# A change to a kernel

A Trainium2 kernel in raw Bass. Each change is traced through the code before it is run; then its result is given, and at the end why.

## The inputs

From the reference program:

~~~python
D_MODEL = 1024
BATCH = 1
SEQ = 512
DEPTH = 2
CHUNK = 64
EPS = 1e-6
ROPE_THETA = 10000.0
A_WIDTH = 512
A_GROUPS = 4
A_GROUP_DIM = A_WIDTH // A_GROUPS
A_BLOCK = 128
B_HEADS = 4
B_HEAD_DIM = 128
B_WIDTH = B_HEADS * B_HEAD_DIM
IDX_HEADS = 8
IDX_DIM = 64
TOPK_MAX = 256
Q_BLOCK = 128
SPLIT_SIZES = (A_WIDTH, A_WIDTH, A_WIDTH,
               B_WIDTH, B_WIDTH, B_WIDTH, B_WIDTH,
               IDX_HEADS * IDX_DIM, IDX_DIM, IDX_HEADS,
               D_MODEL, D_MODEL)
IN_WIDTH = sum(SPLIT_SIZES)
kernel_name = "hybrid_gmlp_dsa_gated_trunk"
_drawn_inputs = setup_inputs
def setup_inputs(seed: int = 0) -> dict:
    key = jax.random.key(seed)
    ks = jax.random.split(key, 16)
    f32 = jnp.float32
    nrm = lambda k, shape, scale: jax.random.normal(k, shape, f32) * scale
    return {
        "x": jax.random.normal(ks[0], (BATCH, SEQ, D_MODEL), f32),
        "norm_g": 1.0 + nrm(ks[1], (DEPTH, D_MODEL), 0.02),
        "w_in": nrm(ks[2], (DEPTH, D_MODEL, IN_WIDTH), D_MODEL ** -0.5),
        "gate_b": nrm(ks[3], (DEPTH, 2, D_MODEL), 0.02),
        "a_ln_g": 1.0 + nrm(ks[4], (DEPTH, A_WIDTH), 0.02),
        "a_ln_b": nrm(ks[5], (DEPTH, A_WIDTH), 0.02),
        "a_ws": nrm(ks[6], (DEPTH, A_GROUPS, A_BLOCK, A_BLOCK), A_BLOCK ** -0.5),
        "a_bs": 1.0 + nrm(ks[7], (DEPTH, A_GROUPS, A_BLOCK), 0.02),
        "q_norm_g": 1.0 + nrm(ks[8], (DEPTH, B_HEAD_DIM), 0.02),
        "k_norm_g": 1.0 + nrm(ks[9], (DEPTH, B_HEAD_DIM), 0.02),
        "w_oa": nrm(ks[10], (DEPTH, A_WIDTH, D_MODEL), A_WIDTH ** -0.5),
        "w_ob": nrm(ks[11], (DEPTH, B_WIDTH, D_MODEL), B_WIDTH ** -0.5),
        "w_out": nrm(ks[12], (DEPTH, D_MODEL, D_MODEL), D_MODEL ** -0.5),
    }
def setup_inputs(seed=0):
    import zlib
    import numpy as np
    out = dict(_drawn_inputs(seed))
    spreads = {}
    factors = {'norm_g': 3.473,
     'gate_b': 8.0,
     'a_ln_g': 8.0,
     'a_ln_b': 8.0,
     'a_bs': 8.0,
     'q_norm_g': 8.0,
     'k_norm_g': 8.0}
    for name, (base, spread) in spreads.items():
        noise = np.random.default_rng([zlib.crc32(name.encode()), seed]).standard_normal(out[name].shape)
        drawn = base * np.exp(spread * noise) if base else spread * noise
        out[name] = __import__('jax').numpy.asarray(drawn.astype(out[name].dtype))
    for name, factor in factors.items():
        out[name] = (out[name] * factor).astype(out[name].dtype)
    return out
~~~

## The kernel

This version passes the check below. Parts that the changes do not touch are left out, as marked.

~~~python
from contextlib import ExitStack
import concourse.bass as bass
import numpy as np
from concourse import mybir
from concourse.alu_op_type import AluOpType as ALU
F32 = mybir.dt.float32
F32R = mybir.dt.float32r
ACT = mybir.ActivationFunctionType
AX = mybir.AxisListType
P = 128
DEPTH, SEQ, D = 2, 512, 1024
CHUNK = 64
EPS = 1e-6
ROPE_THETA = 10000.0
A_WIDTH, A_GROUPS = 512, 4
HEADS, DH = 4, 128
IH, ID = 8, 64
# ... lines 18 to 22 left out
TILES = SEQ // P
ORDER = [1, 0, 3, 2]
assert TOPK >= P
KD = D // P
W512 = 512
SMALL = ID + IH
INDEX = IH * ID + SMALL
ROT_I = (IH + 1) * ID
# ... lines 31 to 34 left out
SILU_HALF = 0.5
GROUPS = [
# ... lines 37 to 41 left out
    ("gb", "w_in", COL["gb"], 4), ("gb", "w_in", COL["gb"] + W512, 4),
# ... lines 43 to 45 left out
N_PARAMS = 5
TOKEN_MAJOR = {"iq", "k", "q", "vb", "va", "out"}
FIRST_JOB = np.cumsum([0] + [g[3] for g in GROUPS]).tolist()
# ... lines 49 to 55 stand in the diff
W_ADDS = {"s5", "s3", "s4", "a22"}
W_HOME = {"a11": (0, 0), "a12": (0, 1), "s5": (1, 0), "s6": (1, 1), "s3": (0, 0), "s4": (1, 0), "a22": (1, 1)}
SUM_BANK = {"a11": (2, 1), "a12": (7, 3), "s5": (5, 6), "s6": (5, 6), "s3": (2, 1), "s4": (2, 1), "a22": (2, 1)}
OPENS = {"a11", "a12", "s5"}
GOES_TO = {"a11": (0, 0, 1), "a12": (0, 0, 1), "s5": (1, 1, -1), "s6": (0, 1, -1), "s3": (0, 1, -1), "s4": (1, 1, -1),
           "a22": (1, 0, 1)}
HALF_K = KD // 2
# ... lines 63 to 70 stand in the diff
    jobs_of(n) for n in ("iq", "k", "q", "vb", "va", "u", "zb", "za", "ga", "oa", "gb", "ob", "out"))
PLAIN = JOB_OUT[0]
BANK_USES = [sum(n % GBANKS == b for n in range(PLAIN)) + (b > 0) for b in range(GBANKS)]
def job_of(name, pos):
    return PLAIN + 2 * PRODUCTS.index(name) + pos
# ... lines 76 to 85 left out
IDX_STEPS = [(b, h) for b in range(1, TILES) for h in range(IH)]
# ... lines 87 to 89 left out
AFTER_MIX = {JOB_ZB[3]: [0, 1], JOB_ZA[0]: [2, 3]}
ATT_STEPS = [(h, b) for b in range(TILES) for h in range(HEADS)]
_slots = list(range(JOB_ZA[2], JOB_GA[-1] + 1)) + JOB_OA[1::2] + JOB_GB
# ... lines 93 to 99 stand in the diff
              23: [(2, 1), (3, 2)], 28: [(3, 2)], 29: [(3, 1)], **{s: [(3, 1)] for s in range(32, 43)}}
class Signal:
    def __init__(self, ctx, nc, name, per_layer, seeded=True):
        self.sem, self.per = ctx.enter_context(nc.semaphore(name)), per_layer
        self.seeded = seeded
    def at(self, layer, n):
        return layer * self.per + (self.per if self.seeded else 0) + n
class Steps:
    def __init__(self, ctx, nc, name):
        self.sem, self.n, self.waited = ctx.enter_context(nc.semaphore(name)), 0, 0
    def link(self, engine, instruction):
        self.mark(instruction)
        self.join(engine)
# ... lines 113 to 123 left out
def trunk(nc, x, norm_g, w_in, gate_b, a_ln_g, a_ln_b, a_ws, a_bs, q_norm_g, k_norm_g, w_oa, w_ob, w_out,
          ident, rope_cs, out):
    ctx = ExitStack()
    with ctx:
        def sb(name, shape, dt=F32, keep=ctx):
            return keep.enter_context(nc.sbuf_tensor(name, shape, dt))
        w_hi1 = sb("w_hi1", [P, KD, W512], F32R)
        with ExitStack() as early:
            index_hi = sb("index_hi", [P, KD, INDEX], F32R, keep=early)
            s_raw = sb("s_raw", [P, KD, SMALL], keep=early)
        w_hi0 = sb("w_hi0", [P, KD, W512], F32R)
        with ExitStack() as early:
            v_a = sb("v_a", [P, TILES, A_WIDTH], keep=early)
            with ExitStack() as inner:
                u_a = sb("u_a", [P, A_GROUPS, SEQ], keep=inner)
# ... lines 139 to 145 left out
        with ExitStack() as early:
            x_sb = sb("x_sb", [P, TILES, D], keep=early)
# ... lines 148 to 150 left out
        h_hi = sb("h_hi", [P, KD, SEQ], F32R)
        h_lo = sb("h_lo", [P, KD, SEQ], F32R)
        w_lo1 = sb("w_lo1", [P, KD, W512], F32R)
        with ExitStack() as early:
            index_lo = sb("index_lo", [P, KD, INDEX], F32R, keep=early)
        w_lo0 = sb("w_lo0", [P, KD, W512], F32R)
        with ExitStack() as early:
            q_t = sb("q_t", [P, HEADS, SEQ], keep=early)
            with ExitStack() as inner:
# ... lines 160 to 169 stand in the diff
            ws_raw = sb("ws_raw", [P, A_GROUPS, P], keep=early)
            ws_t = sb("ws_t", [P, A_GROUPS, P], keep=early)
            kg_bc = sb("kg_bc", [P, DH], keep=early)
            qg_bc = sb("qg_bc", [P, DH], keep=early)
        with ExitStack() as early:
            ya_hi = sb("ya_hi", [P, A_GROUPS, SEQ], F32R, keep=early)
            ya_lo = sb("ya_lo", [P, A_GROUPS, SEQ], F32R, keep=early)
        g_b = sb("g_b", [P, KD, SEQ])
        with ExitStack() as early:
            stage = sb("stage", [P, 2, ROT_I + IH], keep=early)
# ... lines 180 to 187 stand in the diff
        score = sb("score", [P, sum(P * (b + 1) for b in range(1, TILES))])
        eye = sb("eye", [P, P])
        rope = sb("rope", [P, TILES, DH + ID])
        cq, sq, ci, si = (rope[:, :, a:b] for a, b in
                          ((0, DH // 2), (DH // 2, DH), (DH, DH + ID // 2), (DH + ID // 2, DH + ID)))
# ... lines 193 to 209 left out
        bank = [ctx.enter_context(nc.psum_tensor(f"bank{i}", [P, W512], F32)) for i in range(8)]
        def sig(name, per, seeded=True):
            return Signal(ctx, nc, name, per, seeded)
        s_x0 = [ctx.enter_context(nc.semaphore(f"x_in{t}")) for t in range(TILES)]
        s_small_in = sig("small_weights_in", 16, False)
        s_norm0 = ctx.enter_context(nc.semaphore("first_norm_in"))
        s_norm = ctx.enter_context(nc.semaphore("second_norm_in"))
# ... lines 217 to 219 left out
        s_wraw = [ctx.enter_context(nc.semaphore(f"weights_raw{i}")) for i in range(RAW)]
        s_wadd = [ctx.enter_context(nc.semaphore(f"weights_added{i}")) for i in range(RAW)]
        s_whi = sig("weights_hi", UNITS)
        s_wlo = sig("weights_lo", UNITS)
# ... lines 224 to 229 stand in the diff
        s_xt = sig("x_transposed", 2 * TILES)
        s_hhi = sig("h_hi_written", 2 * TILES)
        s_hlo = sig("h_lo_written", 2 * TILES)
        s_job = sig("job_done", NJOBS)
# ... lines 234 to 238 left out
        s_rinv = sig("heads_rstd", 2 * TILES)
        s_rot = sig("tile_rotated", 3 * TILES)
        s_rott = sig("rotated_transposed", 3 * TILES)
        s_rotc = sig("rotated_copied", 3 * TILES)
        s_ilo = sig("index_lo_written", TILES)
        s_idxp = sig("index_logits", len(IDX_STEPS))
        s_relu = sig("index_relu", len(IDX_STEPS))
        s_idx = sig("index_added", len(IDX_STEPS))
# ... lines 247 to 250 left out
        s_wsz = sig("ws_masked", 1)
        s_lnv = sig("ln_variance", 1)
        s_lnstd = sig("ln_std", 1)
        s_ln = sig("ln_applied", TILES)
        s_mix = sig("mixed", A_GROUPS)
        s_um = sig("u_times_mixed", A_GROUPS)
        s_tanh = sig("tanh_half_z", 8)
        s_zused = sig("tanh_half_z_used", 8)
        s_ya = sig("ya_ready", A_GROUPS)
        s_yahi = sig("ya_hi_written", A_GROUPS)
        s_yalo = sig("ya_lo_written", A_GROUPS)
        s_ga = sig("gate_a", KD)
        s_gb = sig("gate_b", KD)
        s_ma = sig("branch_a_gated", KD)
        s_sum = sig("branches_added", KD)
        s_mhi = sig("merged_pair_hi", KD // 2)
        s_mlo = sig("merged_pair_lo", KD // 2)
        s_bhi = sig("merged_bottom_hi", 1)
        s_blo = sig("merged_bottom_lo", 1)
        s_qk = sig("scores", len(ATT_STEPS))
        s_max = sig("score_max", len(ATT_STEPS))
        s_exp = sig("exponentials", len(ATT_STEPS))
        s_prob = sig("probs_scaled", len(ATT_STEPS))
# ... lines 274 to 276 left out
        s_yb = sig("yb_ready", TILES)
        s_ybhi = sig("yb_hi_written", HEADS)
        s_yblo = sig("yb_lo_written", HEADS)
        s_xback = sig("x_reloaded", 16, False)
        s_res = sig("residual_added", len(JOB_OUT))
        s_s5 = sig("s5_pair_made", HALF_K // 2)
        s_s5hi = sig("s5_pair_hi_written", HALF_K // 2)
        s_s5lo = sig("s5_pair_lo_written", HALF_K // 2)
        s_s6 = sig("s6_s3_made", 1)
        s_s4 = sig("s4_made", 1)
        s_shi3 = sig("s6_s3_s4_hi_written", 3)
        s_slo3 = sig("s6_s3_s4_lo_written", 3)
# ... lines 289 to 291 left out
        s_eye = ctx.enter_context(nc.semaphore("identity_in"))
        vec = Steps(ctx, nc, "vector_steps")
        act_ = Steps(ctx, nc, "scalar_steps")
        poo = Steps(ctx, nc, "gpsimd_steps")
        def seed(engine, *signals):
            for s in signals:
                engine.sem_inc(s.sem, s.per)
# ... lines 299 to 306 left out
        def slot_free(layer, g):
            if g >= 2:
                return s_job.at(layer, FIRST_JOB[g - 1])
            return s_job.at(layer, (job_of("s3", 1) + 1 if g == 0 else NJOBS) - NJOBS)
# ... lines 311 to 325 left out
        def out_home(name):
            region, upper = W_HOME[name]
            k = slice(HALF_K * upper, HALF_K * upper + HALF_K)
            return ((w_hi1, w_lo1) if region else (w_hi0, w_lo0)), k
        def home(layer, u):
            if u < OUT_U:
                g, qt = divmod(u, NQ)
# ... lines 333 to 336 left out
            used = dict(a11=FIRST_JOB[OUT_G - 1], a12=FIRST_JOB[OUT_G - 1], s5=PLAIN, s6=PLAIN, s3=job_of("a11", 1) + 1,
                        s4=job_of("s5", 1) + 1, a22=job_of("s6", 1) + 1)[name]
# ... lines 339 to 341 left out
        def top(tile, k=slice(0, HALF_K)):
            return tile[:, k, 0:SEQ // 2]
        def bottom(tile, k=slice(0, HALF_K)):
            return tile[:, k, SEQ // 2:SEQ]
        def left_operand(name):
            upper = slice(HALF_K, KD)
            return {"a11": (top(h_hi), top(h_lo)), "a12": (top(h_hi, upper), top(h_lo, upper)),
                    "a22": (bottom(h_hi, upper), bottom(h_lo, upper)), "s5": (bottom(h_hi), bottom(h_lo)),
# ... lines 350 to 363 stand in the diff
        def _(sp):
            def x_in(i):
                t = ORDER[i]
                sp.dma_start(x_sb[:, t, :], x[t * P:(t + 1) * P, :]).then_inc(s_x0[i], 16)
            x_in(0)
            for layer in range(DEPTH):
                for u in range(UNITS):
                    g, qt = divmod(u, NQ)
# ... lines 372 to 381 left out
                    else:
                        name, matrix, col, _ = GROUPS[g]
                        src = dict(w_in=w_in, w_oa=w_oa, w_ob=w_ob)[matrix][layer:layer + 1]
# ... lines 385 to 399 left out
        def _(pool):
# ... lines 401 to 404 left out
            for layer in range(DEPTH):
# ... lines 406 to 437 left out
                for n in range(2 * TILES):
# ... lines 439 to 444 left out
                    nc.gpsimd.tensor_tensor(tile, tile, g_bc[:].unsqueeze(1).to_broadcast([P, HEADS, DH]),
                                            ALU.mult).then_inc(s_xg.sem, 1)
                    pool.wait_ge(s_xg.sem, s_xg.at(layer, n + 1))
                    times_cos(TILES + n, stage[:, (TILES + n) % 2, 0:HEADS * DH], HEADS, DH, cq[:, n % TILES])
                    if n == 0:
                        pool.dma_start(stash[:, 2:4], x_sb[:, 2:4]).then_inc(s_stash2.sem, 16)
                    if n < N_PARAMS:
                        dst, src = parameters[n]
                        pool.dma_start(dst[:], src).then_inc(s_par.sem, 16)
                pool.wait_ge(s_yblo.sem, s_yblo.at(layer, HEADS))
# ... lines 455 to 468 stand in the diff
                        pool.dma_start(w_raw[:, slot], out_weights(layer, u), accum_op=ALU.add) \
                            .then_inc(s_wadd[slot], 16)
                poo.end_layer(pool)
# ... lines 472 to 478 stand in the diff
                    pe.wait_ge(s_hlo.sem, s_hlo.at(layer, 2 * (t - 1)))
                for half in range(2):
                    dst = bank[3 + 2 * (t % 2) + half]
                    for k in range(4):
                        kk = 4 * half + k
                        last = nc.tensor.transpose(dst[:, k * P:(k + 1) * P], xn[:, t % 2, kk * P:(kk + 1) * P], eye[:])
                    last.then_inc(s_xt.sem, 1)
            def transpose_rotated(layer, n):
                pe.wait_ge(s_rot.sem, s_rot.at(layer, n + 1))
                if n == 0:
                    pe.wait_ge(s_hlo.sem, s_hlo.at(layer, 2 * TILES))
# ... lines 490 to 592 left out
            def job(layer, g, j):
# ... lines 594 to 623 left out
            def index_job(layer, t):
# ... lines 625 to 631 left out
                if ORDER[t] == 0:
                    for k in range(KD):
                        if k % (KD // 2) == 0:
                            pe.wait_ge(s_hlo.sem, s_hlo.at(layer, 2 * t + k // (KD // 2) + 1))
                        if k == KD // 2 and t + 1 < TILES:
                            transpose_x(layer, t + 1)
                        last = products(bank[t % GBANKS], IH * ID, k, SMALL)
                    last.then_inc(s_job.sem, 1)
                    return
                for ks in ((range(KD // 2), range(KD // 2, KD)) if t == 0 else (range(KD),)):
# ... lines 642 to 648 stand in the diff
                        products(bank[t % GBANKS], 0, k)
                    if t == 0:
                        pe.wait_ge(s_slo.sem, s_slo.at(layer, 1))
                    pe.wait_ge(s_small.sem, s_small.at(layer, t))
                    for k in ks:
                        if t == 2 and k == KD // 2:
# ... lines 655 to 669 stand in the diff
                            out_job(layer, n)
                        else:
                            job(layer, g, j)
# ... lines 673 to 683 left out
                            mix(layer, group)
                        if n in AFTER_ATT:
# ... lines 686 to 695 stand in the diff
                sem, value = landed(layer, u)
                act.wait_ge(sem, value)
                act.wait_ge(s_job.sem, free)
                nc.scalar.activation(hi, w_raw[:, raw_slot(layer, u)], ACT.Copy).then_inc(s_whi.sem, 1)
            def merged_hi(layer, pair):
                act.wait_ge(s_sum.sem, s_sum.at(layer, 2 * pair + 2))
                k = slice(2 * pair, 2 * pair + 2)
                nc.scalar.activation(top(h_hi, k), top(g_b, k), ACT.Copy, scale=0.5).then_inc(s_mhi.sem, 1)
            def bottom_hi(layer):
                k = slice(HALF_K, KD)
                act.wait_ge(s_sum.sem, s_sum.at(layer, KD))
                nc.scalar.activation(bottom(h_hi, k), bottom(g_b, k), ACT.Copy, scale=0.5).then_inc(s_bhi.sem, 1)
# ... lines 708 to 714 stand in the diff
                    act.wait_ge(s_job.sem, s_job.at(layer, JOB_OB[-1] + 1))
                if name == "s4":
                    act.wait_ge(s_s4.sem, s_s4.at(layer, 1))
                nc.scalar.activation(left_operand(name)[0], raw_sum(name), ACT.Copy,
                                     scale=-0.5 if name == "s3" else 0.5).then_inc(s_shi3.sem, 1)
            def root(layer, dst, src, scale=1.0):
                return nc.scalar.activation(dst, src, ACT.Sqrt, bias=eps[:], scale=scale)
            def head_std(layer, n, src):
                c = HEADS * n
                for h in range(HEADS):
                    act_.mark(nc.scalar.activation(bank[7][:, h * DH:(h + 1) * DH], src[:, h * DH:(h + 1) * DH], ACT.Square,
                                                   scale=DH ** -0.5, accum_out=ms[:, c + h:c + h + 1]))
                act_.join(act)
                act_.mark(root(layer, std[:, c:c + HEADS], ms[:, c:c + HEADS]))
            def evacuate(layer, n):
                src, free = bank[n % GBANKS], s_free[n % GBANKS]
# ... lines 731 to 813 left out
            def beside(layer, n):
# ... lines 815 to 832 left out
                if n in AFTER_ATT:
# ... lines 834 to 841 left out
                    if i < len(ATT_STEPS):
                        w = P * (ATT_STEPS[i][1] + 1)
                        act.wait_ge(s_max.sem, s_max.at(layer, i + 1))
# ... lines 845 to 849 left out
                for h in SPLIT_YB.get(n, []):
                    act.wait_ge(s_yb.sem, s_yb.at(layer, TILES))
                    nc.scalar.activation(yb_hi[:, h], z_b[:, h], ACT.Copy).then_inc(s_ybhi.sem, 1)
                if n in JOB_OB:
                    d = n - JOB_OB[0]
                    if d == 0:
# ... lines 856 to 872 stand in the diff
                act.wait_ge(s_res.sem, s_res.at(layer, TILE_DONE[ORDER[t]] - len(JOB_OUT)))
                act.wait_ge(s_x0[t], 16)
                if t == 0:
                    act.wait_ge(s_max.sem, s_max.at(layer, 0))
                act_.link(act, nc.scalar.activation(score[:, 0:D], x_sb[:, ORDER[t]], ACT.Square, scale=D ** -0.5,
                                                    accum_out=ms[:, c:c + 1]))
                root(layer, std[:, c:c + 1], ms[:, c:c + 1]).then_inc(s_xstd.sem, 1)
            def h_rounded(layer, t):
                used = job_of("s3", 1) if ORDER[t] < TILES // 2 else JOB_OUT[-1]
                act.wait_ge(s_job.sem, s_job.at(layer, used + 1 - NJOBS))
                for half in range(2):
                    act.wait_ge(s_xt.sem, s_xt.at(layer, 2 * t + half + 1))
# ... lines 885 to 890 stand in the diff
                if layer == 0:
                    rounded(layer, 0)
# ... lines 893 to 908 stand in the diff
                    if AFTER_QI.get(n) == 0:
                        rotated_copied(layer, n)
# ... lines 911 to 914 left out
                    if layer + 1 < DEPTH:
                        if n == JOB_OUT[9]:
                            nc.scalar.preload_act_table(ACT.Sqrt)
# ... lines 918 to 943 stand in the diff
                (hi, lo), _ = home(layer, u)
                nc.vector.tensor_tensor(lo, w_raw[:, raw_slot(layer, u)], hi.bitcast(F32), ALU.subtract) \
                    .then_inc(s_wlo.sem, 1)
            def rotate(layer, n, dst, tile, heads, dim, sin):
                w, half = heads * dim, dim // 2
                src = tile[:, 0:w].rearrange("p (h d) -> p h d", h=heads)
# ... lines 950 to 1013 left out
            def attention_max(layer, i):
# ... lines 1015 to 1023 left out
                nc.vector.tensor_scalar(neg_max[:, i:i + 1], row_max[:, i:i + 1], -ATT_SCALE, None,
                                        ALU.mult).then_inc(s_max.sem, 1)
            def merged_lo(layer, pair):
                k = slice(2 * pair, 2 * pair + 2)
                dve.wait_ge(s_mhi.sem, s_mhi.at(layer, pair + 1))
                nc.vector.scalar_tensor_tensor(top(h_lo, k), top(g_b, k), 0.5, top(h_hi, k).bitcast(F32),
                                               ALU.mult, ALU.subtract).then_inc(s_mlo.sem, 1)
            def bottom_lo(layer):
                k = slice(HALF_K, KD)
                dve.wait_ge(s_bhi.sem, s_bhi.at(layer, 1))
# ... lines 1034 to 1058 stand in the diff
                dve.wait_ge(s_shi3.sem, s_shi3.at(layer, SUMS.index(name) + 1))
                nc.vector.scalar_tensor_tensor(lo, raw_sum(name), -0.5 if name == "s3" else 0.5, hi.bitcast(F32),
                                               ALU.mult, ALU.subtract).then_inc(s_slo3.sem, 1)
            def evacuate(layer, n):
                src, free = bank[n % GBANKS], s_free[n % GBANKS]
                if n in JOB_K or n in JOB_Q:
# ... lines 1065 to 1067 left out
                    nc.vector.reciprocal(rstd[:, c:c + HEADS], std[:, c:c + HEADS]).then_inc(s_rinv.sem, 1)
                elif n in JOB_VA:
# ... lines 1070 to 1075 left out
                    else:
                        vec.link(dve, op)
                        dve.sem_inc(s_lnv.sem, 1)
                elif n in JOB_ZB:
# ... lines 1080 to 1083 left out
                    vec.link(dve, nc.vector.scalar_tensor_tensor(z_b[:, c], t_half[:, c % 2], 1.0, src[:],
                                                                 ALU.add, ALU.mult))
                    dve.sem_inc(free.sem, 1)
                    dve.sem_inc(s_zused.sem, 1)
# ... lines 1088 to 1098 stand in the diff
                    d = n - JOB_OA[0]
                    dve.wait_ge(s_job.sem, s_job.at(layer, n + 1))
                    dve.wait_ge(s_ga.sem, s_ga.at(layer, d + 1))
                    vec.link(dve, nc.vector.scalar_tensor_tensor(g_a[:, d], g_a[:, d], 1.0, src[:], ALU.add, ALU.mult))
                    dve.sem_inc(free.sem, 1)
                    dve.sem_inc(s_ma.sem, 1)
                elif n in JOB_OB:
                    d = n - JOB_OB[0]
                    dve.wait_ge(s_job.sem, s_job.at(layer, n + 1))
                    dve.wait_ge(s_gb.sem, s_gb.at(layer, d + 1))
                    vec.link(dve, nc.vector.scalar_tensor_tensor(g_b[:, d], g_b[:, d], 1.0, src[:], ALU.add, ALU.mult))
                    dve.sem_inc(free.sem, 1)
# ... lines 1111 to 1122 stand in the diff
                    dve.wait_ge(s_job.sem, s_job.at(layer, n + 1))
                    if n == PLAIN:
                        dve.wait_ge(s_xback.sem, s_xback.at(layer, 16))
                    part = x_sb[:, t, half * W512:(half + 1) * W512]
                    b = SUM_BANK[name][pos]
                    if n - PLAIN >= 2:
                        dve.wait_ge(s_res.sem, s_res.at(layer, n - PLAIN - 1))
                    nc.vector.tensor_tensor(part, part, bank[b][:], ALU.add if sign > 0 else ALU.subtract) \
                        .then_inc(s_res.sem, 1)
                    if name == "a22":
                        dve.wait_ge(s_res.sem, s_res.at(layer, n - PLAIN + 1))
# ... lines 1134 to 1140 left out
            def beside(layer, n):
                for i in AFTER_IDX.get(n, []):
                    index_add(layer, i)
                if n == JOB_VB[0]:
                    nc.vector.memset(ws_t[CHUNK:P, :, 0:CHUNK], 0.0).then_inc(s_wsz.sem, 1)
                    dve.wait_ge(s_par.sem, s_par.at(layer, 16 * N_PARAMS))
                    nc.vector.tensor_scalar(gate_half[:], gate_raw[:], 0.5, None, ALU.mult).then_inc(s_ghalf.sem, 1)
                if n == JOB_ZB[0]:
                    dve.wait_ge(s_par.sem, s_par.at(layer, 16 * N_PARAMS))
                    dve.wait_ge(s_lnstd.sem, s_lnstd.at(layer, 1))
                    vec.link(dve, nc.vector.reciprocal(ln_rstd[:], ln_std[:]))
                for t in LN_TILES.get(n, []):
                    ln_apply(layer, t)
                for g in AFTER_MIX.get(n, []):
# ... lines 1155 to 1164 stand in the diff
                    dve.wait_ge(s_yahi.sem, s_yahi.at(layer, c + 1))
                    nc.vector.tensor_tensor(ya_lo[:, c], u_a[:, c], ya_hi[:, c].bitcast(F32), ALU.subtract) \
                        .then_inc(s_yalo.sem, 1)
                if n in AFTER_ATT:
# ... lines 1169 to 1171 left out
                    if i >= 2 and ATT_STEPS[i - 2][0] == HEADS - 1:
# ... lines 1173 to 1175 left out
                        nc.vector.scalar_tensor_tensor(y, y, SILU_HALF, bank[7][:].rearrange("p (h q) -> p h q", h=HEADS),
                                                       ALU.mult, ALU.mult).then_inc(s_yb.sem, 1)
# ... lines 1178 to 1183 left out
            def x_normalised(layer, t):
# ... lines 1185 to 1189 left out
                nc.vector.scalar_tensor_tensor(xn[:, t % 2], x_sb[:, ORDER[t]], rstd[:, c:c + 1], norm_bc[:],
                                               ALU.mult, ALU.mult).then_inc(s_xn.sem, 1)
            def h_remainder(layer, t):
                for half in range(2):
                    dve.wait_ge(s_hhi.sem, s_hhi.at(layer, 2 * t + half + 1))
                    dst = slice(4 * half, 4 * half + 4), slice(ORDER[t] * P, (ORDER[t] + 1) * P)
                    nc.vector.tensor_tensor(h_lo[:, dst[0], dst[1]],
                                            bank[3 + 2 * (t % 2) + half][:].rearrange("p (c q) -> p c q", c=4),
                                            h_hi[:, dst[0], dst[1]].bitcast(F32), ALU.subtract) \
                        .then_inc(s_hlo.sem, 1)
# ... lines 1200 to 1218 stand in the diff
                        for _ in range(count):
# ... lines 1220 to 1260 stand in the diff
                    beside(layer, n)
                    if n >= min(AFTER_ATT):
                        topk(n)
                assert all(v == ROUNDS for v in done.values())
                vec.end_layer(dve)
# ... lines 1266 to 1271 left out
def kernel(x, norm_g, w_in, gate_b, a_ln_g, a_ln_b, a_ws, a_bs, q_norm_g, k_norm_g, w_oa, w_ob, w_out):
# ... lines 1273 to 1275 left out
    norm_g = np.broadcast_to(np.asarray(norm_g)[:, None, :], (DEPTH, P, D))
# ... lines 1277 to 1287 left out
~~~

## The check

Each version is built for the chip and then run in the instruction-level simulator with its race detector on. The run must end, and the outputs must be finite and agree with the reference within bounds. A version can fail by a data race, a semaphore race, a deadlock, NaN or inf, wrong values, a read of memory that it has not written, or a refusal by the build. The simulator fills memory that was never written with NaN and refuses most reads of bytes that still belong to an earlier tile.

## Change 1, to the kernel above

~~~diff
--- before.py
+++ after.py
@@ -49,7 +49,7 @@
 NJOBS = FIRST_JOB[-1]
 NQ = 4
 RAW = 4
-WARM_UP = 20
+WARM_UP = 18
 GBANKS = 3
 PRODUCTS = ["a11", "a12", "s5", "s6", "s3", "s4", "a22"]
 W_BLOCK = {"a11": (0, 0), "a12": (1, 0), "s5": (0, 1), "s6": (1, 1), "s3": (1, 1), "s4": (0, 1), "a22": (1, 0)}
@@ -63,8 +63,7 @@
 OUT_G = len(GROUPS) - 1
 OUT_U = OUT_G * NQ
 UNITS = OUT_U + 2 * len(PRODUCTS)
-LATE_UNITS = [0, 1, 3, 4, 5, 6, 7, 8, 9, 10]
-S6_JOB, S3_JOB, S4_JOB, BOTTOM_JOB = 3, 5, 7, 8
+LATE_UNITS = dict(scalar=[-1, 0, 1, 1, 4, 5, 6, 7, 9, 9], vector=[-1, 1, 2, 3, 5, 6, 7, 8, 9, 10])
 def jobs_of(name):
     return [FIRST_JOB[g] + j for g in range(len(GROUPS)) if GROUPS[g][0] == name for j in range(GROUPS[g][3])]
 JOB_IQ, JOB_K, JOB_Q, JOB_VB, JOB_VA, JOB_U, JOB_ZB, JOB_ZA, JOB_GA, JOB_OA, JOB_GB, JOB_OB, JOB_OUT = (
@@ -93,7 +92,7 @@
 AFTER_ATT = {_slots[i]: i for i in range(len(ATT_STEPS) + 2)}
 SPLIT_YB = {JOB_GB[4]: [0, 1], JOB_GB[5]: [2], JOB_GB[6]: [3]}
 assert min(SPLIT_YB) > max(AFTER_ATT)
-X_AFTER = {2: [1], 3: [2], 4: [3]}
+X_AFTER = {2: [1], 4: [2], 5: [3]}
 ROUNDS = TOPK // 8
 TOPK_SLOTS = {10: [(1, 1)], 11: [(1, 1)], 12: [(1, 2)], 13: [(1, 2)], 14: [(1, 2)], 15: [(1, 3)], 16: [(1, 3)],
               17: [(1, 2)], 18: [(2, 3)], 19: [(2, 3)], 20: [(2, 3)], 21: [(2, 3)], 22: [(2, 3)],
@@ -160,10 +159,12 @@
                 k_t = sb("k_t", [P, HEADS, SEQ], keep=inner)
             with ExitStack() as inner:
                 xn = sb("xn", [P, 2, D], keep=inner)
+        with ExitStack() as early:
+            sb("behind_index_lo", [P, D], keep=early)
+            norm_bc = sb("norm_bc", [P, D], keep=early)
         yb_lo = sb("yb_lo", [P, HEADS, SEQ], F32R)
         yb_hi = sb("yb_hi", [P, HEADS, SEQ], F32R)
         with ExitStack() as early:
-            norm_bc = sb("norm_bc", [P, D], keep=early)
             lng_bc = sb("lng_bc", [P, A_WIDTH], keep=early)
             lnb_bc = sb("lnb_bc", [P, A_WIDTH], keep=early)
             bs_bc = sb("bs_bc", [P, A_GROUPS, P], keep=early)
@@ -180,8 +181,8 @@
             rope_a = sb("rope_a", [P, ROT_I], keep=early)
             rope_b = sb("rope_b", [P, ROT_I], keep=early)
         t_half = sb("t_half", [P, 2, SEQ])
-        silu_z = sb("silu_z", [P, SEQ])
-        um = sb("um", [P, (2 * (ROT_I + IH) + 2 * ROT_I) - 3 * SEQ])
+        silu_um = sb("silu_um", [P, (2 * (ROT_I + IH) + 2 * ROT_I) - 2 * SEQ])
+        silu_z, um = silu_um[:, 0:SEQ], silu_um[:, SEQ:2 * SEQ]
         rot = sb("rot", [P, ROT_I + ID])
         probs = sb("probs", [P, 2, SEQ])
         probs_t = sb("probs_t", [P, SEQ])
@@ -224,6 +225,7 @@
         s_shi = sig("small_weights_hi", 1)
         s_slo = sig("small_weights_lo", 1)
         s_init = ctx.enter_context(nc.semaphore("tiles_initialised"))
+        s_zero = ctx.enter_context(nc.semaphore("zero_tile_written"))
         s_ghalf = sig("gate_bias_halved", 1)
         s_xstd = sig("x_std", TILES)
         s_xn = sig("x_normalised", TILES)
@@ -350,14 +352,15 @@
                     "s6": (small_view(yb_hi, 0), small_view(yb_lo, 0)),
                     "s3": (small_view(yb_hi, 1), small_view(yb_lo, 1)),
                     "s4": (s4_hl[:, 0], s4_hl[:, 1])}[name]
-        s4_raw = t_half[:].rearrange("p a (b q) -> p (a b) q", b=2)
+        s5_s4_raw = t_half[:].rearrange("p a (b q) -> p (a b) q", b=2)
+        s3_raw = silu_um[:, 0:2 * SEQ].rearrange("p (k q) -> p k q", k=HALF_K)
         SUMS = ["s6", "s3", "s4"]
         def raw_sum(name):
-            return {"s6": top(g_b, slice(HALF_K, KD)), "s3": top(g_b), "s4": s4_raw}[name]
+            return {"s6": top(g_b, slice(HALF_K, KD)), "s3": s3_raw, "s4": s5_s4_raw}[name]
         def quarters_in(j, engine):
             g = next(i for i in range(len(GROUPS)) if FIRST_JOB[i] <= j < FIRST_JOB[i + 1])
             if g == OUT_G:
-                return [OUT_U + 4 + i for i, job in enumerate(LATE_UNITS) if job == j - PLAIN]
+                return [OUT_U + 4 + i for i, job in enumerate(LATE_UNITS[engine]) if job == j - PLAIN]
             slots = [0, 1, 2, 2] if GROUPS[g][3] == NQ else dict(scalar=[0, 1, 2, 3], vector=[1, 2, 4, 5])[engine]
             return [NQ * (g + 1) + qt for qt in range(NQ) if slots[qt] == j - FIRST_JOB[g]]
         @block.sync
@@ -455,14 +458,12 @@
                 pool.wait_ge(s_stash.sem, s_stash.at(layer, 16))
                 pool.wait_ge(s_stash2.sem, s_stash2.at(layer, 16))
                 pool.dma_start(x_sb[:], out.rearrange("(t p) d -> p t d", p=P)).then_inc(s_xback.sem, 16)
+                if layer + 1 < DEPTH:
+                    pool.dma_start(norm_bc[:], norm_g[layer + 1]).then_inc(s_norm, 16)
                 for u in range(OUT_U, UNITS):
                     if u == OUT_U + 8 and layer + 1 < DEPTH:
                         pool.wait_ge(s_sum.sem, s_sum.at(layer, KD))
                         small_weights(layer + 1)
-                    if u == UNITS - 2 and layer + 1 < DEPTH:
-                        pool.wait_ge(s_s5lo.sem, s_s5lo.at(layer, HALF_K // 2))
-                        pool.wait_ge(s_slo3.sem, s_slo3.at(layer, 2))
-                        pool.dma_start(norm_bc[:], norm_g[layer + 1]).then_inc(s_norm, 16)
                     if unit_adds(u):
                         slot = raw_slot(layer, u)
                         pool.wait_ge(s_wlo.sem, s_wlo.at(layer, u - RAW + 1))
@@ -472,7 +473,6 @@
         @block.tensor
         def _(pe):
             seed(pe, s_job, s_xt, s_rott, s_idxp, s_wst, s_mix, s_qk, s_pt, s_pv)
-            pe.wait_ge(s_eye, 16)
             def transpose_x(layer, t):
                 pe.wait_ge(s_xn.sem, s_xn.at(layer, t + 1))
                 if t >= 2:
@@ -642,7 +642,7 @@
                     for k in ks:
                         if k % (KD // 2) == 0:
                             pe.wait_ge(s_hlo.sem, s_hlo.at(layer, 2 * t + k // (KD // 2) + 1))
-                        if k == KD // 2 and t + 1 < TILES and (t or not layer):
+                        if k == KD // 2 and t + 1 < TILES:
                             transpose_x(layer, t + 1)
                         if t == 0 and k % 2 == 0:
                             pe.wait_ge(s_wlo.sem, s_wlo.at(layer, k // 2 + 1))
@@ -655,15 +655,17 @@
                             transpose_rotated(layer, 0)
                         last = products(bank[7], half, k)
                 last.then_inc(s_job.sem, 1)
+            pe.wait_ge(s_zero, 1)
             for _ in range(WARM_UP):
-                nc.tensor.transpose(bank[6][:, 0:P], eye[:], eye[:])
+                nc.tensor.matmul(bank[6][:, 0:P], probs_t[:, 0:P], probs_t[:, 0:P], start=True, stop=True)
+            pe.wait_ge(s_eye, 16)
             transpose_x(0, 0)
             for layer in range(DEPTH):
                 for g in range(len(GROUPS)):
                     for j in range(GROUPS[g][3]):
                         n = FIRST_JOB[g] + j
-                        if n >= NJOBS - 2 and layer + 1 < DEPTH:
-                            transpose_x(layer + 1, n - NJOBS + 2)
+                        if n == NJOBS - 2 and layer + 1 < DEPTH:
+                            transpose_x(layer + 1, 0)
                         if g == 0:
                             index_job(layer, j)
                         elif g == OUT_G:
@@ -686,10 +688,10 @@
                             attend(layer, AFTER_ATT[n])
         @block.scalar
         def _(act):
+            act.dma_start(eye[:], ident).then_inc(s_eye, 16)
+            act.dma_start(norm_bc[:], norm_g[0]).then_inc(s_norm0, 16)
             seed(act, s_whi, s_shi, s_xstd, s_hhi, s_small, s_stage, s_rotc, s_relu, s_va, s_u, s_wsc,
                  s_lnstd, s_tanh, s_yahi, s_ga, s_gb, s_mhi, s_exp, s_ptc, s_ybhi, s_bhi, s_s5hi, s_shi3, *s_free)
-            act.dma_start(eye[:], ident).then_inc(s_eye, 16)
-            act.dma_start(norm_bc[:], norm_g[0]).then_inc(s_norm0, 16)
             nc.scalar.preload_act_table(ACT.Sqrt)
             def rounded(layer, u):
                 (hi, _), free = home(layer, u)
@@ -708,7 +710,7 @@
             def s5_rounded(layer, pair):
                 act.wait_ge(s_s5.sem, s_s5.at(layer, pair + 1))
                 k = slice(2 * pair, 2 * pair + 2)
-                nc.scalar.activation(bottom(h_hi, k), bottom(g_b, k), ACT.Copy, scale=0.5).then_inc(s_s5hi.sem, 1)
+                nc.scalar.activation(bottom(h_hi, k), s5_s4_raw[:, k], ACT.Copy, scale=0.5).then_inc(s_s5hi.sem, 1)
             def sum_rounded(layer, name):
                 if name == "s6":
                     act.wait_ge(s_s6.sem, s_s6.at(layer, 1))
@@ -856,17 +858,18 @@
                         act.wait_ge(s_job.sem, s_job.at(layer, JOB_GB[-1] + 1))
                     if d == KD - 1:
                         s5_rounded(layer, 0)
+                        rounded(layer, OUT_U + 4)
                     if d % 2:
                         merged_hi(layer, d // 2)
                     if d == KD - 1:
                         s5_rounded(layer, 1)
-                if n == JOB_OUT[S6_JOB] - 1:
+                if n == JOB_OUT[2]:
                     sum_rounded(layer, "s6")
-                if n == JOB_OUT[S3_JOB] - 1:
+                if n == JOB_OUT[3]:
                     sum_rounded(layer, "s3")
-                if n == JOB_OUT[S4_JOB] - 1:
+                if n == JOB_OUT[7]:
                     sum_rounded(layer, "s4")
-                if n == JOB_OUT[BOTTOM_JOB] - 1:
+                if n == JOB_OUT[8]:
                     bottom_hi(layer)
             def x_std(layer, t):
                 c = 2 * TILES * HEADS + t
@@ -885,6 +888,10 @@
                     nc.scalar.activation(h_hi[:, 4 * half:4 * half + 4, ORDER[t] * P:(ORDER[t] + 1) * P],
                                          bank[3 + 2 * (t % 2) + half][:].rearrange("p (c q) -> p c q", c=4),
                                          ACT.Copy).then_inc(s_hhi.sem, 1)
+            def small_rounded(layer):
+                act.wait_ge(s_small_in.sem, s_small_in.at(layer, 16))
+                act.wait_ge(s_job.sem, slot_free(layer, 0))
+                nc.scalar.activation(index_hi[:, :, W512:INDEX], s_raw[:], ACT.Copy).then_inc(s_shi.sem, 1)
             act.wait_ge(s_init, 1)
             x_std(0, 0)
             for layer in range(DEPTH):
@@ -893,16 +900,16 @@
                     h_rounded(layer, 0)
                     rounded(layer, 1)
                     x_std(layer, 1)
-                act.wait_ge(s_small_in.sem, s_small_in.at(layer, 16))
-                nc.scalar.activation(index_hi[:, :, W512:INDEX], s_raw[:], ACT.Copy).then_inc(s_shi.sem, 1)
                 if layer == 0:
+                    small_rounded(layer)
                     rounded(layer, 2)
-                x_std(layer, 2)
-                if layer == 0:
-                    rounded(layer, 3)
+                    x_std(layer, 2)
+                rounded(layer, 3)
+                if layer:
+                    x_std(layer, 2)
                 x_std(layer, 3)
                 for n in range(NJOBS):
-                    if n + 1 < TILES and (n or not layer):
+                    if n + 1 < TILES:
                         h_rounded(layer, n + 1)
                     for u in quarters_in(n, "scalar"):
                         rounded(layer, u)
@@ -918,26 +925,26 @@
                             x_std(layer + 1, 0)
                         if n == JOB_OUT[10]:
                             x_std(layer + 1, 1)
+                        if n == JOB_OUT[11]:
                             rounded(layer + 1, 0)
-                        if n == JOB_OUT[11]:
-                            rounded(layer + 1, 1)
                         if n == JOB_OUT[12]:
                             h_rounded(layer + 1, 0)
+                            rounded(layer + 1, 1)
+                        if n == JOB_OUT[13]:
+                            small_rounded(layer + 1)
                             rounded(layer + 1, 2)
-                        if n == JOB_OUT[13]:
-                            h_rounded(layer + 1, 1)
-                            rounded(layer + 1, 3)
                 act_.end_layer(act)
         @block.vector
         def _(dve):
-            seed(dve, s_wlo, s_slo, s_ilo, s_ghalf, s_xn, s_hlo, s_rinv, s_rot, s_idx, s_wsz, s_lnv, s_ln, s_um, s_zused,
-                 s_ya, s_yalo, s_ma, s_sum, s_mlo, s_max, s_prob, s_yb, s_yblo, s_res, s_blo, s_s5, s_s5lo, s_s6, s_s4, s_slo3)
+            nc.vector.memset(probs_t[:, 0:P], 0.0).then_inc(s_zero, 1)
             vec.mark(nc.vector.memset(diag[:], 0.0))
             vec.join(dve)
             vec.mark(nc.vector.memset(diag[0:CHUNK, CHUNK:P], FILL))
             vec.mark(nc.vector.memset(eps[:], EPS))
             vec.join(dve)
             dve.sem_inc(s_init, 1)
+            seed(dve, s_wlo, s_slo, s_ilo, s_ghalf, s_xn, s_hlo, s_rinv, s_rot, s_idx, s_wsz, s_lnv, s_ln, s_um, s_zused,
+                 s_ya, s_yalo, s_ma, s_sum, s_mlo, s_max, s_prob, s_yb, s_yblo, s_res, s_blo, s_s5, s_s5lo, s_s6, s_s4, s_slo3)
             vec.end_layer(dve)
             def remainder(layer, u):
                 dve.wait_ge(s_whi.sem, s_whi.at(layer, u + 1))
@@ -1034,25 +1041,25 @@
                 nc.vector.scalar_tensor_tensor(bottom(h_lo, k), bottom(g_b, k), 0.5, bottom(h_hi, k).bitcast(F32),
                                                ALU.mult, ALU.subtract).then_inc(s_blo.sem, 1)
             def s4_sum(layer):
-                dve.wait_ge(s_sum.sem, s_sum.at(layer, HALF_K))
-                nc.vector.tensor_tensor(s4_raw, top(g_b), bottom(g_b), ALU.subtract).then_inc(s_s4.sem, 1)
+                dve.wait_ge(s_s6.sem, s_s6.at(layer, 1))
+                dve.wait_ge(s_s5lo.sem, s_s5lo.at(layer, HALF_K // 2))
+                nc.vector.tensor_tensor(s5_s4_raw, top(g_b), bottom(g_b), ALU.subtract).then_inc(s_s4.sem, 1)
             def s5_sum(layer, pair):
                 k, d = (slice(first + 2 * pair, first + 2 * pair + 2) for first in (0, HALF_K))
-                dve.wait_ge(s_s4.sem, s_s4.at(layer, 1))
                 dve.wait_ge(s_sum.sem, s_sum.at(layer, HALF_K + 2 * pair + 2))
-                nc.vector.tensor_tensor(bottom(g_b, k), bottom(g_b, d), bottom(g_b, k), ALU.subtract) \
+                nc.vector.tensor_tensor(s5_s4_raw[:, k], bottom(g_b, d), bottom(g_b, k), ALU.subtract) \
                     .then_inc(s_s5.sem, 1)
             def s3_s6_sums(layer):
                 upper = slice(HALF_K, KD)
                 dve.wait_ge(s_s5.sem, s_s5.at(layer, HALF_K // 2))
                 dve.wait_ge(s_mlo.sem, s_mlo.at(layer, KD // 2))
-                vec.link(dve, nc.vector.tensor_tensor(top(g_b), bottom(g_b), top(g_b), ALU.add))
-                nc.vector.tensor_tensor(top(g_b, upper), top(g_b), top(g_b, upper), ALU.subtract) \
+                vec.link(dve, nc.vector.tensor_tensor(s3_raw, s5_s4_raw, top(g_b), ALU.add))
+                nc.vector.tensor_tensor(top(g_b, upper), s3_raw, top(g_b, upper), ALU.subtract) \
                     .then_inc(s_s6.sem, 1)
             def s5_remainder(layer, pair):
                 k = slice(2 * pair, 2 * pair + 2)
                 dve.wait_ge(s_s5hi.sem, s_s5hi.at(layer, pair + 1))
-                nc.vector.scalar_tensor_tensor(bottom(h_lo, k), bottom(g_b, k), 0.5, bottom(h_hi, k).bitcast(F32),
+                nc.vector.scalar_tensor_tensor(bottom(h_lo, k), s5_s4_raw[:, k], 0.5, bottom(h_hi, k).bitcast(F32),
                                                ALU.mult, ALU.subtract).then_inc(s_s5lo.sem, 1)
             def sum_remainder(layer, name):
                 hi, lo = left_operand(name)
@@ -1088,11 +1095,11 @@
                 elif n in JOB_ZA:
                     c = n - JOB_ZA[0]
                     dve.wait_ge(s_tanh.sem, s_tanh.at(layer, 4 + c + 1))
-                    vec.link(dve, nc.vector.scalar_tensor_tensor(silu_z[:], t_half[:, c % 2], 1.0, src[:],
+                    vec.link(dve, nc.vector.scalar_tensor_tensor(silu_z, t_half[:, c % 2], 1.0, src[:],
                                                                  ALU.add, ALU.mult))
                     dve.sem_inc(free.sem, 1)
                     dve.sem_inc(s_zused.sem, 1)
-                    vec.link(dve, nc.vector.scalar_tensor_tensor(u_a[:, c], silu_z[:], SILU_HALF, u_a[:, c],
+                    vec.link(dve, nc.vector.scalar_tensor_tensor(u_a[:, c], silu_z, SILU_HALF, u_a[:, c],
                                                                  ALU.mult, ALU.mult))
                     dve.sem_inc(s_ya.sem, 1)
                 elif n in JOB_OA:
@@ -1111,12 +1118,11 @@
                     nc.vector.tensor_tensor(g_b[:, d], g_b[:, d], g_a[:, d], ALU.add).then_inc(s_sum.sem, 1)
                     if d >= 2 and d % 2 == 0:
                         merged_lo(layer, d // 2 - 1)
-                    if d == HALF_K - 1:
-                        s4_sum(layer)
                     if d == KD - 2:
                         s5_sum(layer, 0)
                     if d == KD - 1:
                         s5_sum(layer, 1)
+                        remainder(layer, OUT_U + 4)
                         merged_lo(layer, KD // 2 - 1)
                 elif n in JOB_OUT:
                     name, pos, t, half, sign = tiles_of_job(n)
@@ -1155,10 +1161,10 @@
                     dve.wait_ge(s_mix.sem, s_mix.at(layer, g + 1))
                     dve.wait_ge(s_u.sem, s_u.at(layer, TILES))
                     m = bank[3 + g][:].rearrange("p (n i) -> p n i", n=TILES)
-                    biased = um[:, 0:SEQ].rearrange("p (n i) -> p n i", n=TILES)
+                    biased = um.rearrange("p (n i) -> p n i", n=TILES)
                     vec.link(dve, nc.vector.tensor_tensor(biased, m, bs_bc[:, g].unsqueeze(1).to_broadcast([P, TILES, P]),
                                                           ALU.add))
-                    vec.link(dve, nc.vector.tensor_tensor(u_a[:, g], um[:, 0:SEQ], u_a[:, g], ALU.mult))
+                    vec.link(dve, nc.vector.tensor_tensor(u_a[:, g], um, u_a[:, g], ALU.mult))
                     dve.sem_inc(s_um.sem, 1)
                 if n - 1 in JOB_ZA:
                     c = n - 1 - JOB_ZA[0]
@@ -1200,19 +1206,21 @@
             def first_tile(layer):
                 dve.wait_ge(s_norm if layer else s_norm0, 16)
                 x_normalised(layer, 0)
+            def small_remainder(layer):
+                dve.wait_ge(s_shi.sem, s_shi.at(layer, 1))
+                nc.vector.tensor_tensor(index_lo[:, :, W512:INDEX], s_raw[:], index_hi[:, :, W512:INDEX].bitcast(F32),
+                                        ALU.subtract).then_inc(s_slo.sem, 1)
             first_tile(0)
             for layer in range(DEPTH):
                 if layer == 0:
                     remainder(layer, 0)
                     h_remainder(layer, 0)
                     remainder(layer, 1)
-                dve.wait_ge(s_shi.sem, s_shi.at(layer, 1))
-                nc.vector.tensor_tensor(index_lo[:, :, W512:INDEX], s_raw[:], index_hi[:, :, W512:INDEX].bitcast(F32),
-                                        ALU.subtract).then_inc(s_slo.sem, 1)
                 if layer == 0:
+                    small_remainder(layer)
                     x_normalised(layer, 1)
-                    for qt in range(2, NQ):
-                        remainder(layer, qt)
+                    remainder(layer, 2)
+                remainder(layer, 3)
                 done = {b: 0 for b in range(1, TILES)}
                 def topk(n):
                     for b, count in TOPK_SLOTS.get(n, []):
@@ -1220,41 +1228,42 @@
                             topk_round(b, done[b])
                             done[b] += 1
                 for n in range(NJOBS):
-                    if n + 1 < TILES and (n or not layer):
+                    if n + 1 < TILES:
                         h_remainder(layer, n + 1)
                     if n + 2 < TILES:
                         x_normalised(layer, n + 2)
                     if n - 1 in AFTER_QI:
                         index_remainder(layer, AFTER_QI[n - 1])
+                    if n == JOB_OUT[2]:
+                        s3_s6_sums(layer)
+                    if n == JOB_OUT[7]:
+                        s4_sum(layer)
+                    if n == JOB_OUT[10] and layer + 1 < DEPTH:
+                        first_tile(layer + 1)
                     for u in quarters_in(n, "vector"):
                         remainder(layer, u)
                     if n in JOB_OUT[:2]:
                         s5_remainder(layer, n - JOB_OUT[0])
-                    if n == JOB_OUT[2]:
-                        s3_s6_sums(layer)
-                    if n == JOB_OUT[S6_JOB]:
+                    if n == JOB_OUT[3]:
                         sum_remainder(layer, "s6")
-                    if n == JOB_OUT[S3_JOB]:
+                    if n == JOB_OUT[5]:
                         sum_remainder(layer, "s3")
-                    if n == JOB_OUT[S4_JOB]:
+                    if n == JOB_OUT[8]:
                         sum_remainder(layer, "s4")
-                    if n == JOB_OUT[BOTTOM_JOB]:
+                    if n == JOB_OUT[9]:
                         bottom_lo(layer)
                     if n >= 1 and n - 1 in JOB_IQ + JOB_K + JOB_Q:
                         rotated(layer, n - 1)
                     if layer + 1 < DEPTH:
-                        if n == JOB_OUT[10]:
-                            first_tile(layer + 1)
-                            remainder(layer + 1, 0)
                         if n == JOB_OUT[11]:
                             x_normalised(layer + 1, 1)
-                            remainder(layer + 1, 1)
+                            remainder(layer + 1, 0)
                         if n == JOB_OUT[12]:
                             h_remainder(layer + 1, 0)
+                            remainder(layer + 1, 1)
+                        if n == JOB_OUT[13]:
+                            small_remainder(layer + 1)
                             remainder(layer + 1, 2)
-                        if n == JOB_OUT[13]:
-                            h_remainder(layer + 1, 1)
-                            remainder(layer + 1, 3)
                     if n < min(AFTER_ATT):
                         topk(n)
                     evacuate(layer, n)
~~~

### Trace

1. Hunks in order.
 - `WARM_UP` 20 to 18.
 - `LATE_UNITS` becomes two lists; the `S6_JOB` constants go.
 - `X_AFTER` is re-timed.
 - `norm_bc` moves to a new block behind the pad `behind_index_lo`, ahead of `yb_lo`; `lng_bc` and its followers move down 4096 bytes.
 - `silu_z` and `um` become slices of `silu_um`.
 - `s_zero` is new.
 - `s5_s4_raw` (`t_half`) and `s3_raw` (`silu_um`) take the s5 and s3 sums.
 - Pool: the `norm_bc` load moves up behind the `x_sb` reload and loses two waits.
 - PE: warm-up becomes a matmul on `probs_t`; the `s_eye` wait moves down; `transpose_x` is re-timed.
 - ACT and DVE: seeds move behind DMAs and memsets; the s5/s6/s3/s4, small-weight and next-layer steps are re-timed.

2. Warm-up. `nc.vector.memset(probs_t[:, 0:P], 0.0).then_inc(s_zero, 1)` writes the 128 columns that the matmul reads, and `pe.wait_ge(s_zero, 1)` stands before the loop. Both operands are fp32 in SBUF; the output is 128 fp32 columns of `bank[6]`, within one 2 KiB bank. The identity is first needed in `transpose_x(0, 0)`, which follows `pe.wait_ge(s_eye, 16)`. This closes.

3. Seeds. Does delaying `seed(dve, ...)` let a wait pass early? `at(layer, n)` adds `per` to n, so a late seed can only hold a wait longer. The memsets before it wait on nothing seeded. This closes too.

4. s5, s3, s6 and s4 sums. `s5_sum` writes `s5_s4_raw[:, k]` for k = 0:2 and 2:4. `s3_s6_sums` waits for both s5 pairs and for all of `s_mlo`, writes `s3_raw`, links, then writes `top(g_b, upper)`. `s4_sum` overwrites `s5_s4_raw`: its DVE readers have finished by `s_s6.at(layer, 1)` and `s_s5lo` at 2. The ACT readers finished earlier, since each `s5_remainder` waits for `s_s5hi`. Its inputs, the lower chunks of `g_b`, are no longer overwritten by s5 or s3. Bytes: `silu_um` has 2320 - 1024 = 1296 floats, and `s3_raw` takes 1024. The sums hold.

5. Parameters moved down. Offsets after `yb_hi` are `lng_bc` 0, `lnb_bc` 2048, `bs_bc` 4096, `ws_raw` 6144, `ws_t` 8192, `kg_bc` 10240, `qg_bc` 10752. `ya_hi` covers 0 to 8192 and `ya_lo` 8192 to 16384. Question: does `ya_hi[:, 2]` (4096 to 6144) land on `bs_bc` while mixing still reads it? Groups 2 and 3 are mixed in `beside` of `JOB_ZA[0]`; `s_ya` reaches 3 only in the evacuation of `JOB_ZA[2]`, later on DVE. `ya_lo[:, 0]` now covers `ws_t`; DVE writes it in `beside` of `JOB_ZA[1]`, after waiting `s_mix` for group 3. The ACT wait before `ya_hi` is left out. No fault is shown here.

6. The new place of `norm_bc`. After `w_lo0` ends, call that byte 0. `q_t` is 4 x 512 x 4 = 8192 bytes, with `k_t` or `xn` at 8192 to 16384. That block closes, so its bytes are free again. The reuse is deliberate throughout: 2 x 584 + 2 x 576 = 2320 floats of `stage`, `rope_a` and `rope_b` are exactly `t_half` plus `silu_um`. The new block starts again at 0: `behind_index_lo` 0 to 4096, `norm_bc` 4096 to 8192. It closes, and `yb_lo` takes 0 to 8192, `yb_hi` 8192 to 16384. `index_lo` is 8 x 584 x 4 = 18688 bytes against 16384 for `w_lo0`, so its tail of 2304 bytes stays within the pad. The pad thus avoids `index_lo`, but `norm_bc` is the same memory as `yb_lo[:, 2:4]`.

7. First-layer use of that place. `norm_bc` is loaded from `norm_g[0]` on ACT's queue and read by `x_normalised` for tiles 0 to 3, the last at DVE n = 1. Heads 2 and 3 of `q_t` share its bytes, but they come from query jobs, which follow on PE the index jobs that need every tile of `h`. The first layer's use is ordered.

8. The reload during layer 0. Pool runs `pool.wait_ge(s_yblo.sem, s_yblo.at(layer, HEADS))`, the two stash waits, the `x_sb` reload, and then `pool.dma_start(norm_bc[:], norm_g[layer + 1]).then_inc(s_norm, 16)`. Nothing further is waited for. Signal `s_yblo` at HEADS means that `yb_lo` has just been written. Who still reads it? The `ob` jobs multiply the attention branch, held as `yb_hi` plus `yb_lo`, by `w_ob`; they are the consumers for which the remainder is made. Their product lines are left out, but they cannot take the remainder before it exists. PE's reads of heads 2 and 3 therefore begin after the same event that releases the DMA. The increment `s_norm` is awaited only by DVE in `first_tile`, and no wait before the DMA names an `ob` job.

9. Could another line order the pair? The removed block waited for `s_s5lo` at 2 and `s_slo3` at 2, at u == UNITS - 2, when `norm_bc` lay over `g_b[:, 0:2]`. Those waits went with it. Pool's stash waits concern copies issued early in the layer. The Trainium skill's DMA page says that the ordering an author has is a completion semaphore waited for before issue; queue position does not supply it. The suspicion stands: an unordered DMA write against PE reads.

10. A second conflict in the same bytes. `"s3": (small_view(yb_hi, 1), small_view(yb_lo, 1))` and the s6 entry with index 0 are each 4 x 256 floats, 4096 bytes. Two separate views fill all 8192 bytes of `yb_lo`, so one or both cover `norm_bc`. The body of `small_view` is left out, but no disjoint pair leaves `norm_bc` untouched. DVE writes them at `JOB_OUT[3]` and `JOB_OUT[5]`, while `first_tile(layer + 1)` reads `norm_bc` at `JOB_OUT[10]`. These writes also have no wait on `s_norm`. Even a quick DMA would leave layer 1 normalised with remainders in place of its gains.

11. Next-layer `xn`. `xn` lies over `yb_hi`, rewritten from `JOB_OUT[10]` on, after the s6 and s3 products in job order; the wait inside `x_normalised` is left out, and nothing shown points at a fault.

12. Ranking. The reload into `yb_lo[:, 2:4]` conflicts first with the `ob` products, on every schedule, since no chain of semaphores joins them. Wrong gains in layer 1 follow later. All sizes and operands look buildable, and no cycle appeared. The forecast is a data race between the Pool DMA into `norm_bc` and PE's reads of `yb_lo`, reported before any output is compared.

Verdict before the run: it fails with a data race (chance of passing: 5 in 100).

### Result

The version failed with a data race.

~~~text
RaceCondition: Single-core race (core 0)
WRITE(norm_bc) without proper synchronization with prior op READ(yb_lo) which is PE instruction #1589, but this WRITE is only synchronized with PE instructions through #1558. The current op is SDMA packets on SWDGE queue 0 (qPoolDynamic) engines 0,1,2,3,4,5,6,7,8,9,10,11,12,13,14,15 (#12 on engine 0).
Prior Instruction I-2404 :  PE Matmult wait:S[yb_lo_written]>=7 out=[dt.float32@bank2_set:[[512, 128], [1, 512]]] in=[dt.float32r@yb_lo_set+1024:[[2048, 128], [1, 512]], dt.float32r@w_hi1_set+2048:[[4096, 128], [1, 128]]] start_tensor_calc=False stop_tensor_calc=False tile_size=(128, 128) tile_position=(0, 0) 
Current Instruction I-413 :  PL DMACopy out=[dt.float32@norm_bc_set:[[1024, 128], [1, 1024]]] in=[dt.float32@in_norm_g_set+131072:[[1024, 128], [1, 1024]]] queue=qPoolDynamic mode=Copy oob_is_err=True cce_op=AluOpType.bypass single_packet=False ant_dge_precooked=False  update:S[second_norm_in]+=16
~~~

## Trying a fix

Step 8 found it: PE #1589 reads `yb_lo` from element 1024, head 2, while Pool's reload is ordered only through PE #1558. Step 10's s3 view likely shares those bytes, so the reload must follow `job_of("s3", 1)`; after the unit loop that wait delays no weight addition.

~~~diff
--- before.py
+++ after.py
@@ -459,6 +459,4 @@
                 pool.wait_ge(s_stash2.sem, s_stash2.at(layer, 16))
                 pool.dma_start(x_sb[:], out.rearrange("(t p) d -> p t d", p=P)).then_inc(s_xback.sem, 16)
-                if layer + 1 < DEPTH:
-                    pool.dma_start(norm_bc[:], norm_g[layer + 1]).then_inc(s_norm, 16)
                 for u in range(OUT_U, UNITS):
                     if u == OUT_U + 8 and layer + 1 < DEPTH:
@@ -470,4 +468,7 @@
                         pool.dma_start(w_raw[:, slot], out_weights(layer, u), accum_op=ALU.add) \
                             .then_inc(s_wadd[slot], 16)
+                if layer + 1 < DEPTH:
+                    pool.wait_ge(s_job.sem, s_job.at(layer, job_of("s3", 1) + 1))
+                    pool.dma_start(norm_bc[:], norm_g[layer + 1]).then_inc(s_norm, 16)
                 poo.end_layer(pool)
         @block.tensor
~~~

The wait covers the `ob`, s6 and s3 products, and through PE's own waits the DVE writes before them. `first_tile` at `JOB_OUT[10]` then waits for a load that needs only `JOB_OUT[9]` and Pool's last additions, whose `s_wlo` count is reached at `JOB_OUT[6]`, so no cycle appears. The new place keeps its size. The remaining risk is a second fault in the re-timed steps, which the first run may have stopped before reaching. Chance of passing: 82 in 100.

The patched version passed the check.

The run confirms that the reload, held for `job_of("s3", 1)`, races with nothing and that `first_tile` still gets its gains without a deadlock; the patched version was not run on a chip. It does not show that the s3 view shares the bytes, which rests on the left-out `small_view`, nor whether a wait for the `ob` jobs alone would fail. The patch cures the fault and gives up the early reload.

## Why change 1 failed

The rule rests on the message and on the Trainium skill's page "Trainium Architecture — The Big Picture", which calls concurrent access to the same memory without synchronisation a real hazard. A DMA that overwrites bytes must be ordered after their earlier readers have finished; a signal that the bytes were written does not give that order. Before the change `norm_bc` lay over `g_b[:, 0:2]`, and the waits on `s_s5lo` and `s_slo3` held the load. The result on a chip could be wrong too, since the DMA can put gains into operands still to be read; this was not run.

The trace in hindsight. Steps 6, 8 and 9 decided it: the overlap, the early DMA and the lost waits. Step 8 is false in "PE's reads of heads 2 and 3 therefore begin after the same event that releases the DMA": Pool needs a count of 8, while the reported head 2 read needs 7 and can begin earlier. The conflict remains. The result settles step 8's left-out `ob` product lines as far as head 2. Step 10, the remainders written into the same bytes, rested on the unprinted `small_view`. The message does not test it; the patched version orders the reload after the s3 products, so it passes whichever way that view falls. Steps 5 and 11 left unseen waits open; the patched version keeps those placements and passed.

To carry over. When a load is issued earlier or its tile moves into reused memory, compute the tile's offset against every tile sharing that region, and check that the DMA is ordered, directly or through other waits, after the last readers of the earlier tiles, not merely after their writers.
